# A change to a kernel

A Trainium2 kernel in Tile. Each change is traced through the code before it is run; then its result is given, and at the end why.

## The inputs

From the reference program:

~~~python
D_MODEL = 4096
BATCH = 1
SEQ = 256
DEPTH = 1
MIX_WIDTH = D_MODEL
CONV_WIDTH = MIX_WIDTH // 2
ATTN_WIDTH = MIX_WIDTH - CONV_WIDTH
HEAD_DIM = 128
N_Q_HEADS = ATTN_WIDTH // HEAD_DIM
N_KV_HEADS = max(1, N_Q_HEADS // 4)
GQA_GROUP = N_Q_HEADS // N_KV_HEADS
KV_WIDTH = N_KV_HEADS * HEAD_DIM
WINDOW = 128
BLOCK = 128
DN_ALPHA = (2.0 * DEPTH) ** 0.25
DN_BETA = (8.0 * DEPTH) ** -0.25
LN_EPS = 1e-5
NEG_INF = -1e30
OFF_CB = 0
OFF_CC = OFF_CB + CONV_WIDTH
OFF_CH = OFF_CC + CONV_WIDTH
OFF_CZ = OFF_CH + CONV_WIDTH
OFF_Q = OFF_CZ + CONV_WIDTH
OFF_K = OFF_Q + ATTN_WIDTH
OFF_V = OFF_K + KV_WIDTH
OFF_AZ = OFF_V + KV_WIDTH
PROJ_WIDTH = OFF_AZ + ATTN_WIDTH
kernel_name = "hybrid_shortconv_swa_deepnorm_encoder"
_drawn_inputs = setup_inputs
def setup_inputs(seed: int = 0) -> dict:
    key = jax.random.key(seed)
    ks = jax.random.split(key, 10)
    x = jax.random.normal(ks[0], (BATCH, SEQ, D_MODEL), jnp.float32)
    emb_ln_g = 1.0 + 0.02 * jax.random.normal(ks[1], (D_MODEL,), jnp.float32)
    emb_ln_b = 0.02 * jax.random.normal(ks[2], (D_MODEL,), jnp.float32)
    col_scale = (jnp.ones((PROJ_WIDTH,), jnp.float32)
                 .at[OFF_CH:OFF_CZ].set(DN_BETA)
                 .at[OFF_V:OFF_AZ].set(DN_BETA))
    w_in = (jax.random.normal(ks[3], (DEPTH, D_MODEL, PROJ_WIDTH), jnp.float32)
            * (D_MODEL ** -0.5) * col_scale)
    conv_w = jax.random.normal(ks[4], (DEPTH, 3, CONV_WIDTH), jnp.float32) * (3.0 ** -0.5)
    sink = 0.5 * jax.random.normal(ks[5], (DEPTH, N_Q_HEADS), jnp.float32)
    w_out = (jax.random.normal(ks[6], (DEPTH, MIX_WIDTH, D_MODEL), jnp.float32)
             * (MIX_WIDTH ** -0.5) * DN_BETA)
    ln_g = 1.0 + 0.02 * jax.random.normal(ks[7], (DEPTH, D_MODEL), jnp.float32)
    ln_b = 0.02 * jax.random.normal(ks[8], (DEPTH, D_MODEL), jnp.float32)
    return {"x": x, "emb_ln_g": emb_ln_g, "emb_ln_b": emb_ln_b, "w_in": w_in,
            "conv_w": conv_w, "sink": sink, "w_out": w_out, "ln_g": ln_g, "ln_b": ln_b}
def setup_inputs(seed=0):
    import zlib
    import numpy as np
    out = dict(_drawn_inputs(seed))
    spreads = {}
    factors = {'emb_ln_g': 2.707, 'emb_ln_b': 2.752, 'sink': 64.0, 'ln_g': 7.968, 'ln_b': 7.991}
    for name, (base, spread) in spreads.items():
        noise = np.random.default_rng([zlib.crc32(name.encode()), seed]).standard_normal(out[name].shape)
        drawn = base * np.exp(spread * noise) if base else spread * noise
        out[name] = __import__('jax').numpy.asarray(drawn.astype(out[name].dtype))
    for name, factor in factors.items():
        out[name] = (out[name] * factor).astype(out[name].dtype)
    return out
~~~

## The kernel

This version passes the check below.

~~~python
import math
from contextlib import ExitStack
import concourse.bass as bass
import concourse.tile as tile
from concourse import mybir
from concourse._compat import with_exitstack
F32 = mybir.dt.float32
F32R = mybir.dt.float32r
AF = mybir.ActivationFunctionType
ALU = mybir.AluOpType
AX = mybir.AxisListType
P = 128
D = 4096
S = 256
KT = D // P
HEADS = 16
GROUP = 4
CONV_T = 16
WINDOW = 128
LN_EPS = 1e-5
ALPHA = 2.0 ** 0.25
NEG = -1e32
HK = KT // 2
PIECE = HK * P
CHUNKS = [512] * 7 + [256] * 2
Y_ORDER = list(range(16, 32)) + list(range(16))
C_CB, C_CC, C_CH, C_CZ, C_Q, C_K, C_V, C_AZ = 0, 4, 8, 12, 16, 20, 21, 22
NG = HEADS // GROUP
W = 512
PK = PIECE // W
NPC = KT // PK
IN_ORDER = [C_K, C_V]
for _g in range(NG):
    IN_ORDER += [C_AZ + _g, C_Q + _g]
for _c in range(NG):
    IN_ORDER += [C_CC + _c, C_CH + _c, C_CZ + _c, C_CB + _c]
NS = 6
HW = W // 2
HT = S // 2
S_FIRST = IN_ORDER.index(C_CZ)
S_LAST = len(IN_ORDER) - 2
S_UNITS = "s S s S S s S s S S s".split()
def units(ci):
    if not S_FIRST <= ci <= S_LAST:
        return [("in", ci, q) for q in range(NPC)]
    q, p, us = 2 * NS // PK, 0, []
    for u in S_UNITS:
        if u == "s":
            us.append(("in", ci, q))
            q += 1
        else:
            us.append(("pair", ci, p))
            p += 1
    assert q == NPC and p == NS
    return us
IN_STEPS = [u for ci in range(len(IN_ORDER)) for u in units(ci)]
IN_PIECES = [u[1:] for u in IN_STEPS if u[0] == "in"]
IN_PAIRS = [u[1:] for u in IN_STEPS if u[0] == "pair"]
N_IN = len(IN_STEPS)
@with_exitstack
def encoder_kernel(ctx: ExitStack, tc: tile.TileContext, x, emb_g, emb_b, wi, ws, conv_w, sink, wo, ln_g, ln_b, out):
    nc = tc.nc
    PSUM = bass.MemoryType.PSUM
    const = ctx.enter_context(tc.tile_pool(name="const", bufs=1))
    wpool = ctx.enter_context(tc.tile_pool(name="wpool", bufs=3))
    small = ctx.enter_context(tc.tile_pool(name="small", bufs=4))
    ps_acc = ctx.enter_context(tc.tile_pool(name="ps_acc", bufs=4, space=PSUM))
    pps = ExitStack()
    ps_att = pps.enter_context(tc.tile_pool(name="ps_att", bufs=4, space=PSUM))
    ps_p = None
    dram = ctx.enter_context(tc.tile_pool(name="dram", bufs=1, space=bass.MemoryType.DRAM))
    yd = [dram.tile([P, GROUP, S], F32, name=f"yd{q}") for q in range(NPC - 1)]
    ctx.enter_context(tc.manual_schedule())
    steps = list(IN_STEPS)
    chunks = []
    c0 = 0
    for w in CHUNKS:
        pk = PIECE // w
        chunks.append((c0, w, pk, len(steps)))
        for q in range(KT // pk):
            steps.append(("out", c0 * KT // PIECE, q))
        c0 += w
    raw, wh, wl = {}, {}, {}
    def load(j, to=None):
        if j >= len(steps):
            return
        kind, a, b = steps[j]
        if kind == "pair":
            to = raw[j] = pc.tile([P, PIECE], F32, name="praw", bufs=3)
            nc.sync.dma_start(out=to[:, 0:4 * HW], in_=ws[IN_PAIRS.index((a, b))])
        else:
            if to is None:
                to = raw[j] = wpool.tile([P, PIECE], F32, name="wraw")
            nc.sync.dma_start(out=to, in_=wi[IN_PIECES.index((a, b))] if kind == "in" else wo[a + b])
    def sums(j):
        if j >= len(steps) or steps[j][0] != "pair":
            return
        r = raw[j].rearrange("p (b w) -> p b w", w=HW)
        nc.vector.tensor_tensor(r[:, 4:6, :], r[:, 1:3, :], r[:, 0:1, :].to_broadcast([P, 2, HW]), op=ALU.add)
        nc.vector.tensor_tensor(r[:, 6, :], r[:, 5, :], r[:, 1, :], op=ALU.add)
        nc.vector.tensor_tensor(r[:, 7, :], r[:, 6, :], r[:, 3, :], op=ALU.add)
    def part(j, t):
        return t[:, HW:] if steps[j][0] == "pair" else t
    def split_hi(j):
        over = j == len(steps) - 1
        wh[j] = wpool.tile([P, PIECE], F32R, name="whi", tag="wraw" if over else "whi")
        nc.scalar.activation(part(j, wh[j]), part(j, raw[j]), AF.Copy)
    def split_lo(j):
        over = j == len(steps) - 1
        wl[j] = wpool.tile([P, PIECE], F32R, name="wlo", tag="wraw" if over else "wlo")
        nc.vector.tensor_tensor(part(j, wl[j]), part(j, raw.pop(j)), part(j, wh[j]).bitcast(F32), op=ALU.subtract)
    def split(j):
        if j < len(steps):
            split_hi(j)
            split_lo(j)
    ident = const.tile([P, P], F32, name="ident")
    nc.gpsimd.memset(ident, 1.0)
    nc.gpsimd.affine_select(ident, ident, pattern=[[1, P]], base=0, channel_multiplier=-1,
                            compare_op=ALU.is_equal, fill=0.0)
    g_c = const.tile([P, KT], F32, name="g_c")
    b_c = const.tile([P, KT], F32, name="b_c")
    cw = const.tile([P, CONV_T, 3], F32, name="cw")
    sk = const.tile([P, HEADS], F32, name="sk")
    xT = const.tile([P, KT, 2 * S], F32R, name="xT")
    musd = const.tile([P, 2, 4], F32, name="musd")
    eps_t = const.tile([P, 1], F32, name="eps_t")
    nc.vector.memset(eps_t, LN_EPS)
    acc = {}
    def mm(j):
        _, ci, q = steps[j]
        hi, lo = wh.pop(j), wl.pop(j)
        first = j == 0 or steps[j - 1][1] != ci
        last = j == N_IN - 1 or steps[j + 1][1] != ci
        for k in range(PK):
            kt = q * PK + k
            for i in range(2):
                if first and k == 0:
                    acc[ci, i] = ps_acc.tile([P, W], F32, name="acc")
                a = acc[ci, i]
                xh, xl = xT[:, kt, i * P:(i + 1) * P], xT[:, kt, S + i * P:S + (i + 1) * P]
                hk, lk = hi[:, k * W:(k + 1) * W], lo[:, k * W:(k + 1) * W]
                nc.tensor.matmul(a, xh, hk, start=(first and k == 0), stop=False)
                nc.tensor.matmul(a, xh, lk, start=False, stop=False)
                nc.tensor.matmul(a, xl, hk, start=False, stop=(last and k == PK - 1))
    pacc, SC = {}, None
    def mm_pair(j):
        _, ci, p = steps[j]
        hi, lo = (t.pop(j).rearrange("p (b w) -> p b w", w=HW) for t in (wh, wl))
        if p == 0:
            for k in range(2):
                pacc[ci, k] = ps_p.tile([P, 2, HW], F32, name="pacc")
        a, b = 2 * p, 2 * p + 1
        x = lambda kt, i: (xT[:, kt, i * HT:(i + 1) * HT], xT[:, kt, S + i * HT:S + (i + 1) * HT])
        sc = lambda k: (SC[:, p, 0, k, :], SC[:, p, 1, k, :])
        p0, p1, c0, c1 = pacc[ci, 0], pacc[ci, 1], acc[ci, 0], acc[ci, 1]
        for (ah, al), w, o, opens, closes in (
                (x(a, 0), 2, p0[:, 0, :], True, False), (x(b, 0), 3, c0[:, 0:HW], False, False),
                (sc(3), 1, c0[:, HW:W], False, False), (x(b, 1), 7, c1[:, 0:HW], False, False),
                (sc(0), 5, p1[:, 1, :], True, False), (sc(1), 6, p0[:, 1, :], False, True),
                (sc(2), 4, p1[:, 0, :], False, True)):
            nc.tensor.matmul(o, ah, hi[:, w, :], start=(opens and p == 0), stop=False)
            nc.tensor.matmul(o, ah, lo[:, w, :], start=False, stop=False)
            nc.tensor.matmul(o, al, hi[:, w, :], start=False, stop=(closes and p == NS - 1))
    def small_chain(dst, w):
        sd = small.tile([P, w], F32, name="sd")
        nc.scalar.activation(sd, dst[:, :, 1], AF.Sqrt, bias=eps_t)
        v = small.tile([P, w], F32, name="v")
        nc.vector.tensor_scalar(v, dst[:, :, 1], LN_EPS, -0.5, op0=ALU.add, op1=ALU.mult)
        y0 = small.tile([P, w], F32, name="y0")
        nc.vector.reciprocal(y0, sd)
        t = small.tile([P, w], F32, name="t")
        nc.vector.tensor_tensor(t, y0, y0, op=ALU.mult)
        nc.vector.tensor_tensor(t, t, v, op=ALU.mult)
        nc.vector.scalar_tensor_tensor(dst[:, :, 2], t, 1.5, y0, op0=ALU.add, op1=ALU.mult)
        nc.vector.scalar_tensor_tensor(dst[:, :, 3], dst[:, :, 0], -1.0, dst[:, :, 2], op0=ALU.mult, op1=ALU.mult)
    with tc.tile_pool(name="pro", bufs=1) as pro:
        warm = small.tile([P, 1], F32, name="sd")
        nc.scalar.activation(warm, eps_t, AF.Sqrt)
        xs = [pro.tile([P, D], F32, name=f"x{i}") for i in range(2)]
        hT = pro.tile([P, KT, S], F32, name="hT")
        def x_load(i):
            for c0, c1 in ((0, 1024), (1024, 2048), (2048, 3072), (3072, 3584), (3584, 4096)):
                nc.sync.dma_start(out=xs[i][:, c0:c1], in_=x[i * P:(i + 1) * P, c0:c1])
        first = [wpool.tile([P, PIECE], F32, name=f"first{j}", tag="whi") for j in range(2)]
        x_load(0)
        nc.sync.dma_start(out=g_c, in_=emb_g)
        nc.sync.dma_start(out=b_c, in_=emb_b)
        load(0, first[0])
        load(1, first[1])
        x_load(1)
        for j in range(2, 4):
            load(j)
        nc.sync.dma_start(out=cw, in_=conv_w)
        nc.sync.dma_start(out=sk, in_=bass.AP(tensor=sink.tensor, offset=sink.offset, ap=[[0, P], [1, HEADS]]))
        load(4)
        NQ = KT // 4
        st = [pro.tile([P, NQ, 6], F32, name=f"st{i}") for i in range(2)]
        def stats(i, c):
            nc.vector.bn_stats(st[i][:, c, :], xs[i][:, c * 512:(c + 1) * 512])
        def stats_end(i):
            nc.vector.bn_aggr(musd[:, i, 0:2], st[i])
            small_chain(musd[:, i:i + 1, :], 1)
        def norm(i, q):
            sl = slice(q * 512, (q + 1) * 512)
            nc.vector.tensor_scalar(xs[i][:, sl], xs[i][:, sl], musd[:, i, 0:1], musd[:, i, 2:3],
                                    op0=ALU.subtract, op1=ALU.mult)
        def transp(i, q, pool, name):
            pt = pool.tile([P, 4, P], F32, name=name)
            for k in range(4):
                kt = q * 4 + k
                nc.tensor.transpose(pt[:, k, :], xs[i][:, kt * P:(kt + 1) * P], ident)
            return pt
        def turned1(i, q, pt):
            for k in range(4):
                kt = q * 4 + k
                nc.scalar.activation(hT[:, kt, i * P:(i + 1) * P], pt[:, k, :], AF.Identity, scale=g_c[:, kt:kt + 1],
                                     bias=b_c[:, kt:kt + 1])
        pair = {}
        def transp2(q, tiles=(0, 1)):
            for half in range(2):
                if tiles[0] == 0:
                    pair[q, half] = ps_att.tile([P, 2, S], F32, name="att")
                for k in range(2):
                    kt = q * 4 + half * 2 + k
                    for i in tiles:
                        nc.tensor.transpose(pair[q, half][:, k, i * P:(i + 1) * P], xs[i][:, kt * P:(kt + 1) * P],
                                            ident)
        def turned2(q):
            for half in range(2):
                pt = pair.pop((q, half))
                for k in range(2):
                    kt = q * 4 + half * 2 + k
                    nc.scalar.activation(hT[:, kt, :], pt[:, k, :], AF.Identity, scale=g_c[:, kt:kt + 1],
                                         bias=b_c[:, kt:kt + 1])
        for i in range(2):
            acc[0, i] = ps_acc.tile([P, W], F32, name="acc")
        def first_mm(q, i):
            for k in range(PK):
                kt = q * PK + k
                nc.tensor.matmul(acc[0, i], hT[:, kt, i * P:(i + 1) * P], first[q][:, k * W:(k + 1) * W],
                                 start=(kt == 0), stop=False)
        def x_split(q):
            sl = slice(q * 4, q * 4 + 4)
            nc.vector.tensor_copy(xT[:, sl, 0:S], hT[:, sl, :])
            nc.vector.tensor_tensor(xT[:, sl, S:2 * S], hT[:, sl, :], xT[:, sl, 0:S].bitcast(F32), op=ALU.subtract)
        for c in range(NQ):
            stats(0, c)
        stats_end(0)
        wu = ps_att.tile([P, 512], F32, name="att")
        for _ in range(2):
            nc.tensor.matmul(wu, ident, xs[0][:, 3072:3584], start=True, stop=True)
        t0 = []
        for q in range(2):
            norm(0, q)
            t0.append(transp(0, q, ps_att, "att"))
        for q in range(2):
            turned1(0, q, t0[q])
            first_mm(q, 0)
        for q in range(2, NQ):
            norm(0, q)
        for c in range(NQ):
            stats(1, c)
        transp2(2, (0,))
        transp2(3, (0,))
        stats_end(1)
        split_hi(2)
        for q in range(NQ):
            norm(1, q)
        t1 = [transp(1, q, ps_acc, "acc") for q in range(2)]
        transp2(2, (1,))
        turned1(1, 0, t1[0])
        first_mm(0, 1)
        transp2(3, (1,))
        turned1(1, 1, t1[1])
        first_mm(1, 1)
        turned2(2)
        split_lo(2)
        load(5)
        x_split(2)
        turned2(3)
        x_split(3)
        split(3)
        load(6)
        transp2(4)
        mm(2)
        turned2(4)
        x_split(4)
        split(4)
        load(7)
        transp2(5)
        mm(3)
        turned2(5)
        x_split(5)
        split(5)
        load(8)
        transp2(6)
        mm(4)
        turned2(6)
        x_split(6)
        split(6)
        load(9)
        transp2(7)
        mm(5)
        turned2(7)
        x_split(7)
        split(7)
        load(10)
        mm(6)
        split(8)
        load(11)
        x_split(0)
        split(9)
        load(12)
        x_split(1)
    n_pro = 7
    tab = const.tile([P, 2, S], F32, name="tab")
    ph = ExitStack()
    pa = ph.enter_context(tc.tile_pool(name="pa", bufs=1))
    def build_tab():
        ti = pa.tile([P, 2, S], F32, name="ti", tag="s")
        nc.gpsimd.iota(ti, pattern=[[-P, 2], [1, S]], base=0, channel_multiplier=-1,
                       allow_small_or_imprecise_dtypes=True)
        tf = pa.tile([P, 2, S], F32, name="tf", tag="p", bufs=3)
        nc.vector.tensor_scalar(tf, ti, -1.0, None, op0=ALU.mult)
        nc.vector.tensor_tensor(tf, tf, ti, op=ALU.max)
        nc.vector.tensor_scalar(ti, tf, float(WINDOW), NEG, op0=ALU.is_gt, op1=ALU.mult)
        nc.vector.tensor_tensor(tab, ti, tf, op=ALU.subtract)
    def token_tile(pool, name, ci, func, scale=1.0):
        t = pool.tile([P, 2, W], F32, name=name, tag="tm")
        for i in range(2):
            nc.scalar.activation(t[:, i, :], acc.pop((ci, i)), func, scale=scale)
        return t
    def turned(t):
        banks = []
        for b in range(2):
            ps = ps_att.tile([P, 2, S], F32, name="att")
            for c in range(2):
                for i in range(2):
                    nc.tensor.transpose(ps[:, c, i * P:(i + 1) * P], t[:, i, (2 * b + c) * P:(2 * b + c + 1) * P], ident)
            banks.append(ps)
        return banks
    def halves(hi, lo, src):
        nc.scalar.activation(hi, src, AF.Copy)
        nc.vector.tensor_tensor(lo, src, hi.bitcast(F32), op=ALU.subtract)
    st_ = {}
    kT = pa.tile([P, NG, 2, S], F32R, name="kT")
    v = pa.tile([P, 2, 2, W], F32R, name="v")
    def end_k(ci, g):
        st_["k"] = token_tile(pa, "k", ci, AF.Copy)
    def k_turn(g):
        for b, ps in enumerate(turned(st_.pop("k"))):
            halves(kT[:, 2 * b:2 * b + 2, 0, :], kT[:, 2 * b:2 * b + 2, 1, :], ps)
    def end_v(ci, g):
        for i in range(2):
            halves(v[:, i, 0, :], v[:, i, 1, :], acc.pop((ci, i)))
    def end_z(ci, g):
        st_["z"] = token_tile(pa, "z", ci, AF.Silu)
    def z_turn(g):
        zT = st_["zT"] = pa.tile([P, GROUP, S], F32, name="zT")
        for b, ps in enumerate(turned(st_.pop("z"))):
            nc.scalar.activation(zT[:, 2 * b:2 * b + 2, :], ps, AF.Copy)
    def end_q(ci, g):
        st_["q"] = token_tile(pa, "q", ci, AF.Copy, P ** -0.5)
    def q_turn(g):
        for b, ps in enumerate(turned(st_.pop("q"))):
            q = st_["q", b] = pa.tile([P, 2, 2, S], F32R, name="qhl", bufs=2)
            halves(q[:, 0, :, :], q[:, 1, :, :], ps)
    def scores(h):
        g, a = h // GROUP, h % 2
        q = st_["q", h % GROUP // 2]
        s_ps = ps_att.tile([P, 2, S], F32, name="att")
        for b in range(2):
            o = s_ps[:, b, :]
            qh, ql = q[:, 0, a, b * P:(b + 1) * P], q[:, 1, a, b * P:(b + 1) * P]
            nc.tensor.matmul(o, qh, kT[:, g, 0, :], start=True, stop=False)
            nc.tensor.matmul(o, qh, kT[:, g, 1, :], start=False, stop=False)
            nc.tensor.matmul(o, ql, kT[:, g, 0, :], start=False, stop=True)
        slope = 2.0 ** (-8.0 * (h + 1) / HEADS)
        s = pa.tile([P, 2, S], F32, name="s")
        nc.vector.scalar_tensor_tensor(s, tab, slope, s_ps, op0=ALU.mult, op1=ALU.add)
        m = small.tile([P, 2], F32, name="m")
        nc.vector.tensor_reduce(m, s, axis=AX.X, op=ALU.max)
        nm = small.tile([P, 2], F32, name="nm")
        nc.vector.tensor_scalar(nm, m, sk[:, h:h + 1], -1.0, op0=ALU.max, op1=ALU.mult)
        p = pa.tile([P, 2, S], F32, name="p", bufs=3)
        den = small.tile([P, 2], F32, name="den")
        es = small.tile([P, 2], F32, name="es")
        for b in range(2):
            nc.scalar.activation(p[:, b, :], s[:, b, :], AF.Exp, bias=nm[:, b:b + 1], accum_out=den[:, b:b + 1])
        nc.scalar.activation(es, nm, AF.Exp, bias=sk[:, h:h + 1])
        nc.vector.tensor_tensor(den, den, es, op=ALU.add)
        rd = small.tile([P, 2], F32, name="rd")
        nc.vector.reciprocal(rd, den)
        for b in range(2):
            nc.vector.tensor_scalar(p[:, b, :], p[:, b, :], rd[:, b:b + 1], None, op0=ALU.mult)
        st_["p", h] = p
    def p_tr(h):
        p = st_.pop(("p", h))
        t_ps = ps_att.tile([P, 2, S], F32, name="att")
        for kb in range(2):
            for b in range(2):
                nc.tensor.transpose(t_ps[:, kb, b * P:(b + 1) * P], p[:, b, kb * P:(kb + 1) * P], ident)
        t = st_["pT", h] = pa.tile([P, 2, 2, S], F32R, name="pT", bufs=2)
        halves(t[:, 0, :, :], t[:, 1, :, :], t_ps)
    def pv(h):
        t, g = st_.pop(("pT", h)), h // GROUP
        o_ps = ps_att.tile([P, S], F32, name="att")
        for kb in range(2):
            vh, vl = v[:, kb, 0, g * P:(g + 1) * P], v[:, kb, 1, g * P:(g + 1) * P]
            nc.tensor.matmul(o_ps, vh, t[:, 0, kb, :], start=(kb == 0), stop=False)
            nc.tensor.matmul(o_ps, vh, t[:, 1, kb, :], start=False, stop=False)
            nc.tensor.matmul(o_ps, vl, t[:, 0, kb, :], start=False, stop=(kb == 1))
        if h % GROUP == 0:
            st_["ya"] = pa.tile([P, GROUP, S], F32, name="ya")
        nc.vector.tensor_tensor(st_["ya"][:, h % GROUP, :], o_ps, st_["zT"][:, h % GROUP, :], op=ALU.mult)
        if h % GROUP == GROUP - 1:
            nc.sync.dma_start(out=yd[g], in_=st_["ya"])
    pc = None
    def open_pc():
        nonlocal pc, SC, ps_att, ps_p
        ph.close()
        pc = ph.enter_context(tc.tile_pool(name="pc", bufs=1))
        SC = pc.tile([P, NS, 2, 4, HT], F32R, name="SC")
        pps.close()
        ps_att = pps.enter_context(tc.tile_pool(name="ps_att2", bufs=2, space=PSUM))
        ps_p = pps.enter_context(tc.tile_pool(name="ps_p", bufs=2, space=PSUM))
    def x_sums(q):
        sl = slice(4 * q, 4 * q + 4)
        xf = pc.tile([P, 2, 2, S], F32, name="xf", tag="ug")
        nc.vector.tensor_tensor(xf.rearrange("p r k t -> p (r k) t"), xT[:, sl, 0:S].bitcast(F32),
                                xT[:, sl, S:2 * S].bitcast(F32), op=ALU.add)
        a11, a12, a21, a22 = (xf[:, :, k, i * HT:(i + 1) * HT] for i in range(2) for k in range(2))
        s = pc.tile([P, 2, 4, HT], F32, name="s", tag="t")
        for k, o0, o1, op in ((0, a21, a22, ALU.subtract), (1, s[:, :, 0, :], a11, ALU.subtract),
                              (2, a11, a21, ALU.subtract), (3, a12, s[:, :, 1, :], ALU.add)):
            nc.vector.tensor_tensor(s[:, :, k, :], o0, o1, op=op)
        for r in range(2):
            halves(SC[:, 2 * q + r, 0, :, :], SC[:, 2 * q + r, 1, :, :], s[:, r, :, :])
    def pair_sums(ci):
        e = st_["e", ci] = pc.tile([P, 2, 2, HW], F32, name="e")
        p0, p1 = (pacc.pop((ci, k)) for k in range(2))
        nc.scalar.activation(e[:, 0, 0, :], p0[:, 0, :], AF.Copy)
        u = e[:, 1, 0, :]
        nc.vector.tensor_tensor(u, e[:, 0, 0, :], p0[:, 1, :], op=ALU.add)
        nc.vector.tensor_tensor(e[:, 0, 1, :], p1[:, 1, :], u, op=ALU.subtract)
        nc.vector.tensor_tensor(u, u, p1[:, 0, :], op=ALU.add)
        nc.vector.tensor_tensor(e[:, 1, 1, :], p1[:, 1, :], e[:, 1, 0, :], op=ALU.subtract)
    def whole(t, ci):
        e = st_.pop(("e", ci))
        for i in range(2):
            nc.vector.tensor_tensor(t[:, i, :], acc.pop((ci, i)), e[:, i, :, :].rearrange("p b w -> p (b w)"),
                                    op=ALU.add)
    def conv_tile(name, ci, func):
        if ("e", ci) not in st_:
            return token_tile(pc, name, ci, func)
        t = pc.tile([P, 2, W], F32, name=name, tag="tm")
        whole(t, ci)
        if func is not AF.Copy:
            nc.scalar.activation(t, t, func)
        return t
    def product(name, ci, t):
        u = pc.tile([P, 2, W], F32, name=name, tag="ug")
        if ("e", ci) in st_:
            whole(u, ci)
            nc.vector.tensor_tensor(u, u, t, op=ALU.mult)
        else:
            for i in range(2):
                nc.vector.tensor_tensor(u[:, i, :], acc.pop((ci, i)), t[:, i, :], op=ALU.mult)
        return u
    def end_cc(ci, c):
        st_["c"] = conv_tile("cc", ci, AF.Copy)
    def end_ch(ci, c):
        st_["u"] = product("u", ci, st_["c"])
    def conv(c):
        t = st_["t"] = pc.tile([P, 4, S], F32, name="t")
        for b, ps in enumerate(turned(st_.pop("u"))):
            for a in range(2):
                k, d, u = 4 * c + 2 * b + a, t[:, 2 * b + a, :], ps[:, a, :]
                nc.scalar.activation(d, u, AF.Identity, scale=cw[:, k, 1:2])
                nc.vector.scalar_tensor_tensor(d[:, 1:S], u[:, 0:S - 1], cw[:, k, 0:1], d[:, 1:S],
                                               op0=ALU.mult, op1=ALU.add)
                nc.vector.scalar_tensor_tensor(d[:, 0:S - 1], u[:, 1:S], cw[:, k, 2:3], d[:, 0:S - 1],
                                               op0=ALU.mult, op1=ALU.add)
    def end_cz(ci, c):
        st_["s"] = conv_tile("sz", ci, AF.Silu)
    def end_cb(ci, c):
        st_["g"] = product("g", ci, st_["s"])
    def gate(c):
        y = st_["yc"] = st_["t"]
        for b, ps in enumerate(turned(st_.pop("g"))):
            nc.vector.tensor_tensor(y[:, 2 * b:2 * b + 2, :], ps, y[:, 2 * b:2 * b + 2, :], op=ALU.mult)
        if c < NG - 1:
            nc.sync.dma_start(out=yd[NG + c], in_=y)
    def y_load(q):
        t = st_["y", q] = pc.tile([P, GROUP, S], F32, name="yl", tag="praw", bufs=3)
        nc.sync.dma_start(out=t, in_=yd[q])
    def y_split(q):
        y = st_.pop(("y", q)) if q < NPC - 1 else st_.pop("yc")
        d = xT[:, 4 * q:4 * q + 4, :]
        halves(d[:, :, 0:S], d[:, :, S:2 * S], y)
    build_tab()
    later = {}
    def at(j, fn, *a):
        later.setdefault(j, []).append((fn, a))
    ENDS = [(C_AZ, end_z), (C_V, end_v), (C_K, end_k), (C_Q, end_q), (C_CZ, end_cz), (C_CH, end_ch), (C_CC, end_cc),
            (C_CB, end_cb)]
    def chunk_end(j, ci):
        c0, fn = next((c, f) for c, f in ENDS if IN_ORDER[ci] >= c)
        g = IN_ORDER[ci] - c0
        fn(ci, g)
        turn = {end_z: z_turn, end_k: k_turn, end_q: q_turn, end_ch: conv, end_cb: gate}.get(fn)
        if turn:
            at(j + 1 + (S_FIRST <= ci <= S_LAST), turn, g)
        if fn is end_q:
            h = g * GROUP
            for t, f, a in ((2, scores, 0), (2, scores, 1), (3, scores, 2), (4, p_tr, 0), (4, p_tr, 1), (4, scores, 3),
                            (5, pv, 0), (5, p_tr, 2), (6, pv, 1), (6, p_tr, 3), (7, pv, 2), (8, pv, 3)):
                at(j + t, f, h + a)
    c_ch0 = IN_ORDER.index(C_CH)
    nxt = n_pro + 6
    for j in range(n_pro, N_IN):
        kind, ci, q = steps[j]
        mm_pair(j) if kind == "pair" else mm(j)
        for fn, a in later.pop(j, []):
            fn(*a)
        if ci == len(IN_ORDER) - 1:
            if q < NPC - 1:
                y_load(q)
            if q:
                y_split(q - 1)
        if kind == "pair" and q == NS - 1:
            at(j + 1, pair_sums, ci)
        if ci == c_ch0 and q in (1, 3, 5):
            x_sums(q // 2)
        if steps[j + 1][1] != ci or j == N_IN - 1:
            if ci == c_ch0 - 1:
                open_pc()
            if S_FIRST <= ci <= S_LAST:
                at(j + 1, chunk_end, j + 1, ci)
            else:
                chunk_end(j, ci)
        while nxt <= j + (7 if S_FIRST <= steps[min(nxt, N_IN - 1)][1] <= S_LAST else 6):
            load(nxt)
            nxt += 1
        sums(j + 4)
        split(j + 3)
    ncs = len(chunks)
    res = {}
    p2 = R = st2 = ms2 = rows = t5 = lhs5 = None
    def bcast(src, a, n):
        return bass.AP(tensor=src.tensor, offset=src.offset + a, ap=[[0, P], [1, n]])
    emb_gr, emb_br = ctx_rows["g"], ctx_rows["b"]
    def open_p2():
        nonlocal p2, R, st2, ms2, rows, t5, lhs5, ps_att
        ph.close()
        pps.close()
        ps_att = ctx.enter_context(tc.tile_pool(name="ps_att3", bufs=4, space=PSUM))
        p2 = ctx.enter_context(tc.tile_pool(name="p2", bufs=1))
        R = p2.tile([P, 2, D], F32, name="R")
        st2 = [p2.tile([P, ncs, 6], F32, name=f"s2{i}") for i in range(2)]
        ms2 = p2.tile([P, 2, 4], F32, name="ms2")
        rows = p2.tile([P, D], F32R, name="rows")
        t5 = p2.tile([P, 2, P], F32, name="t5")
        nc.vector.memset(t5, 0.0)
        nc.vector.memset(t5[:, :, 3:5], 1.0)
        lhs5 = p2.tile([P, 2, P], F32R, name="lhs5")
    def build_rows():
        for src, slots_h, slot_l in ((ln_g, (0, 1), 2), (ln_b, (3,), 4)):
            w = p2.tile([KT, P], F32, name="lnw")
            nc.sync.dma_start(out=w, in_=src.rearrange("(a b) -> a b", b=P))
            hl = p2.tile([KT, 2, P], F32R, name="lnhl")
            nc.vector.tensor_copy(hl[:, 0, :], w)
            nc.vector.tensor_tensor(hl[:, 1, :], w, hl[:, 0, :].bitcast(F32), op=ALU.subtract)
            for r in slots_h:
                nc.sync.dma_start(out=rows[r:r + 1, :].bitcast(F32), in_=hl[:, 0, :].bitcast(F32))
            nc.sync.dma_start(out=rows[slot_l:slot_l + 1, :].bitcast(F32), in_=hl[:, 1, :].bitcast(F32))
    def res_load(n):
        if n >= ncs:
            return
        c0, w, _, _ = chunks[n]
        t = "z" if n == ncs - 1 else ""
        gb = p2.tile([P, 3, w], F32, name="gb" + t)
        xc = p2.tile([P, 2, w], F32, name="xc" + t)
        nc.sync.dma_start(out=gb[:, 0, :], in_=bcast(emb_gr, c0, w))
        nc.sync.dma_start(out=gb[:, 1, :], in_=bcast(emb_br, c0, w))
        nc.sync.dma_start(out=gb[:, 2, :], in_=bcast(ln_g, c0, w))
        for i in range(2):
            nc.sync.dma_start(out=xc[:, i, :], in_=x[i * P:(i + 1) * P, c0:c0 + w])
        res[n] = gb, xc
    def residual(n):
        gb, xc = res[n]
        for i in range(2):
            nc.vector.tensor_scalar(xc[:, i, :], xc[:, i, :], musd[:, i, 0:1], musd[:, i, 2:3],
                                    op0=ALU.subtract, op1=ALU.mult)
            nc.vector.tensor_tensor(xc[:, i, :], xc[:, i, :], gb[:, 0, :], op=ALU.mult)
            nc.vector.tensor_tensor(xc[:, i, :], xc[:, i, :], gb[:, 1, :], op=ALU.add)
    oacc = {}
    def mm_out(j, n, halves, k0=0, k1=None):
        c0, w, pk, j0 = chunks[n]
        hi, lo = wh[j], wl[j]
        for k in range(k0, k1 or pk):
            s = (j - j0) * pk + k
            for i in halves:
                if s == 0:
                    oacc[n, i] = ps_acc.tile([P, 512], F32, name="acc")[:, 0:w]
                o = oacc[n, i]
                yh, yl = xT[:, s, i * P:(i + 1) * P], xT[:, s, S + i * P:S + (i + 1) * P]
                hk, lk = hi[:, k * w:(k + 1) * w], lo[:, k * w:(k + 1) * w]
                nc.tensor.matmul(o, yh, hk, start=(s == 0), stop=False)
                nc.tensor.matmul(o, yh, lk, start=False, stop=False)
                nc.tensor.matmul(o, yl, hk, start=False, stop=(s == KT - 1))
    def end_out(n, i):
        c0, w, _, _ = chunks[n]
        r = R[:, i, c0:c0 + w]
        nc.vector.scalar_tensor_tensor(r, res[n][1][:, i, :], ALPHA, oacc.pop((n, i)), op0=ALU.mult, op1=ALU.add)
        nc.vector.bn_stats(st2[i][:, n, :], r)
        return r
    def end_out2(n, i, r):
        nc.vector.tensor_tensor(r, r, res[n][0][:, 2, :], op=ALU.mult)
    def finish_lhs(n, i):
        r = end_out(n, i)
        nc.vector.bn_aggr(ms2[:, i, 0:2], st2[i])
        small_chain(ms2[:, i:i + 1, :], 1)
        ch = small.tile([P, 1], F32R, name="ch")
        c = ms2[:, i, 3:4]
        nc.vector.tensor_copy(ch, c)
        nc.vector.tensor_tensor(t5[:, i, 1:2], c, ch.bitcast(F32), op=ALU.subtract)
        nc.vector.tensor_copy(t5[:, i, 0:3:2], ch.bitcast(F32).to_broadcast([P, 2]))
        end_out2(n, i, r)
    def finish_tr(i):
        tp = ps_att.tile([P, P], F32, name="att")
        nc.tensor.transpose(tp, t5[:, i, :], ident)
        nc.scalar.activation(lhs5[0:5, i, :], tp[0:5, :], AF.Copy)
    def finish_out(i, cs):
        for c in cs:
            sl = slice(c * 512, (c + 1) * 512)
            sh = ps_att.tile([P, 512], F32, name="att")
            nc.tensor.matmul(sh, lhs5[0:5, i, :], rows[0:5, sl], start=True, stop=True)
            nc.vector.scalar_tensor_tensor(R[:, i, sl], R[:, i, sl], ms2[:, i, 2:3], sh, op0=ALU.mult, op1=ALU.add)
            if c % 2 == 1 and c < 7 or c >= 6:
                s0 = c if c >= 6 else c - 1
                sl = slice(s0 * 512, (c + 1) * 512)
                (nc.sync if c % 4 == 1 or c == 6 else nc.scalar).dma_start(out=out[i * P:(i + 1) * P, sl], in_=R[:, i, sl])
    for n, (c0, w, pk, j0) in enumerate(chunks):
        npc = KT // pk
        for q in range(npc):
            j = j0 + q
            mm_out(j, n, (0,) if n == ncs - 1 else (0, 1))
            for fn, a in later.pop(j, []):
                fn(*a)
            if j == N_IN:
                y_split(NPC - 1)
            if j == N_IN + 1:
                open_p2()
                res_load(0)
            load(j + 6)
            if j + 3 < len(steps) - 1:
                split(j + 3)
            if j + 4 == len(steps) - 1:
                split(j + 4)
            if q == (0 if n == ncs - 1 else 5 if n == 0 else min(2, npc - 1)):
                residual(n)
            if n == 1 and q == 4:
                build_rows()
                nc.scalar.activation(small.tile([P, 1], F32, name="sd"), eps_t, AF.Sqrt)
            if n == ncs - 3 and q == 4:
                res_load(ncs - 1)
        if n < ncs - 1:
            for i in range(2):
                end_out2(n, i, end_out(n, i))
            if n + 1 < ncs - 1:
                res_load(n + 1)
    last_mm = chunks[-1][3]
    n = ncs - 1
    finish_lhs(n, 0)
    mm_out(last_mm, n, (1,))
    mm_out(last_mm + 1, n, (1,))
    finish_tr(0)
    mm_out(last_mm + 2, n, (1,), 0, 2)
    finish_out(0, range(0, 4))
    mm_out(last_mm + 2, n, (1,), 2, 8)
    mm_out(last_mm + 3, n, (1,), 0, 1)
    finish_out(0, range(4, 8))
    mm_out(last_mm + 3, n, (1,), 1, 8)
    finish_lhs(n, 1)
    finish_tr(1)
    finish_out(1, range(8))
ctx_rows = {}
_OUTS = [((S, D), 'float32')]
def kernel(**inputs):
    import numpy as _np
    import concourse.bacc as _bacc
    import concourse.tile as _tile
    from concourse import mybir as _mybir
    from concourse.bass_utils import run_bass_kernel_spmd as _run
    a = {k: _np.asarray(v) for k, v in inputs.items()}
    col = lambda v: _np.ascontiguousarray(v.reshape(KT, P).T)
    w_in = a["w_in"].reshape(KT, P, len(IN_ORDER), W)[:, :, IN_ORDER]
    wi = _np.stack([w_in[q * PK:(q + 1) * PK, :, ci].transpose(1, 0, 2).reshape(P, PIECE) for ci, q in IN_PIECES])
    ws = _np.stack([_np.stack([w_in[2 * p + k, :, ci, h * HW:(h + 1) * HW] for k, h in ((0, 1), (1, 1), (0, 0), (1, 0))],
                              axis=1).reshape(P, 4 * HW) for ci, p in IN_PAIRS])
    wo4 = a["w_out"].reshape(KT, P, D)[Y_ORDER].transpose(1, 0, 2)
    cuts = _np.cumsum([0] + CHUNKS)
    wo = _np.concatenate([wo4[:, :, c0:c1].reshape(P, -1) for c0, c1 in zip(cuts[:-1], cuts[1:])], axis=1)
    wo = _np.ascontiguousarray(wo.reshape(P, -1, PIECE).transpose(1, 0, 2))
    arrays = {
        "x": _np.ascontiguousarray(a["x"].reshape(S, D)),
        "emb_g": col(a["emb_ln_g"]),
        "emb_b": col(a["emb_ln_b"]),
        "wi": wi,
        "ws": ws,
        "conv_w": _np.ascontiguousarray(a["conv_w"].reshape(3, CONV_T, P).transpose(2, 1, 0)),
        "sink": _np.ascontiguousarray(a["sink"].reshape(HEADS)),
        "wo": wo,
        "ln_g": _np.ascontiguousarray(a["ln_g"].reshape(D)),
        "ln_b": _np.ascontiguousarray(a["ln_b"].reshape(D)),
        "emb_g_row": _np.ascontiguousarray(a["emb_ln_g"].reshape(D)),
        "emb_b_row": _np.ascontiguousarray(a["emb_ln_b"].reshape(D)),
    }
    nc = _bacc.Bacc("TRN2", target_bir_lowering=False, num_devices=1)
    ap = {}
    for k, v in arrays.items():
        ap[k] = nc.dram_tensor(f"in_{k}", v.shape, _mybir.dt.from_np(v.dtype), kind="ExternalInput").ap()
    o = nc.dram_tensor("out_0", (S, D), _mybir.dt.float32, kind="ExternalOutput").ap()
    ctx_rows["g"], ctx_rows["b"] = ap["emb_g_row"], ap["emb_b_row"]
    with _tile.TileContext(nc) as tc:
        encoder_kernel(tc, ap["x"], ap["emb_g"], ap["emb_b"], ap["wi"], ap["ws"], ap["conv_w"], ap["sink"], ap["wo"],
                       ap["ln_g"], ap["ln_b"], o)
    r = _run(nc, [{f"in_{k}": v for k, v in arrays.items()}], core_ids=[0])
    return r.results[0]["out_0"].reshape(1, S, D)
~~~

## The check

Each version is built for the chip and then run in the instruction-level simulator with its race detector on. The run must end, and the outputs must be finite and agree with the reference within bounds. A version can fail by a data race, a semaphore race, a deadlock, NaN or inf, wrong values, a read of memory that it has not written, or a refusal by the build. The simulator fills memory that was never written with NaN and refuses most reads of bytes that still belong to an earlier tile. Tile gives a tile its slot at its first write; tiles of one tag take their slots in the order in which the code first writes them, while other ready work may be reordered; a deadlock over slots is found when the kernel is built.

## Change 1, to the kernel above

~~~diff
--- before.py
+++ after.py
@@ -331,14 +331,13 @@
             nc.scalar.activation(t[:, i, :], acc.pop((ci, i)), func, scale=scale)
         return t
     def turned(t):
-        banks = []
-        for b in range(2):
-            ps = ps_att.tile([P, 2, S], F32, name="att")
-            for c in range(2):
-                for i in range(2):
-                    nc.tensor.transpose(ps[:, c, i * P:(i + 1) * P], t[:, i, (2 * b + c) * P:(2 * b + c + 1) * P], ident)
-            banks.append(ps)
-        return banks
+        return [turned_bank(t, b) for b in range(2)]
+    def turned_bank(t, b):
+        ps = ps_att.tile([P, 2, S], F32, name="att")
+        for c in range(2):
+            for i in range(2):
+                nc.tensor.transpose(ps[:, c, i * P:(i + 1) * P], t[:, i, (2 * b + c) * P:(2 * b + c + 1) * P], ident)
+        return ps
     def halves(hi, lo, src):
         nc.scalar.activation(hi, src, AF.Copy)
         nc.vector.tensor_tensor(lo, src, hi.bitcast(F32), op=ALU.subtract)
@@ -430,7 +429,7 @@
         nc.vector.tensor_tensor(xf.rearrange("p r k t -> p (r k) t"), xT[:, sl, 0:S].bitcast(F32),
                                 xT[:, sl, S:2 * S].bitcast(F32), op=ALU.add)
         a11, a12, a21, a22 = (xf[:, :, k, i * HT:(i + 1) * HT] for i in range(2) for k in range(2))
-        s = pc.tile([P, 2, 4, HT], F32, name="s", tag="t")
+        s = pc.tile([P, 2, 4, HT], F32, name="s", tag="tm")
         for k, o0, o1, op in ((0, a21, a22, ALU.subtract), (1, s[:, :, 0, :], a11, ALU.subtract),
                               (2, a11, a21, ALU.subtract), (3, a12, s[:, :, 1, :], ALU.add)):
             nc.vector.tensor_tensor(s[:, :, k, :], o0, o1, op=op)
@@ -458,46 +457,57 @@
         if func is not AF.Copy:
             nc.scalar.activation(t, t, func)
         return t
-    def product(name, ci, t):
+    def factor(name, ci):
         u = pc.tile([P, 2, W], F32, name=name, tag="ug")
         if ("e", ci) in st_:
             whole(u, ci)
-            nc.vector.tensor_tensor(u, u, t, op=ALU.mult)
         else:
             for i in range(2):
-                nc.vector.tensor_tensor(u[:, i, :], acc.pop((ci, i)), t[:, i, :], op=ALU.mult)
+                nc.vector.tensor_copy(u[:, i, :], acc.pop((ci, i)))
         return u
+    def product(key, other):
+        u = st_[key]
+        nc.vector.tensor_tensor(u, u, st_[other], op=ALU.mult)
     def end_cc(ci, c):
         st_["c"] = conv_tile("cc", ci, AF.Copy)
     def end_ch(ci, c):
-        st_["u"] = product("u", ci, st_["c"])
-    def conv(c):
-        t = st_["t"] = pc.tile([P, 4, S], F32, name="t")
-        for b, ps in enumerate(turned(st_.pop("u"))):
-            for a in range(2):
-                k, d, u = 4 * c + 2 * b + a, t[:, 2 * b + a, :], ps[:, a, :]
-                nc.scalar.activation(d, u, AF.Identity, scale=cw[:, k, 1:2])
-                nc.vector.scalar_tensor_tensor(d[:, 1:S], u[:, 0:S - 1], cw[:, k, 0:1], d[:, 1:S],
-                                               op0=ALU.mult, op1=ALU.add)
-                nc.vector.scalar_tensor_tensor(d[:, 0:S - 1], u[:, 1:S], cw[:, k, 2:3], d[:, 0:S - 1],
-                                               op0=ALU.mult, op1=ALU.add)
+        st_["u"] = factor("u", ci)
+    def conv_tr(c, b):
+        if b == 0:
+            st_["t"] = [pc.tile([P, 2, S], F32, name=f"t{k}") for k in range(2)]
+        ps = st_["ps", b] = turned_bank(st_["u"], b)
+        for a in range(2):
+            k = 4 * c + 2 * b + a
+            nc.scalar.activation(st_["t"][b][:, a, :], ps[:, a, :], AF.Identity, scale=cw[:, k, 1:2])
+    def conv_mul(c, b):
+        ps = st_.pop(("ps", b))
+        for a in range(2):
+            k, d, u = 4 * c + 2 * b + a, st_["t"][b][:, a, :], ps[:, a, :]
+            nc.vector.scalar_tensor_tensor(d[:, 1:S], u[:, 0:S - 1], cw[:, k, 0:1], d[:, 1:S],
+                                           op0=ALU.mult, op1=ALU.add)
+            nc.vector.scalar_tensor_tensor(d[:, 0:S - 1], u[:, 1:S], cw[:, k, 2:3], d[:, 0:S - 1],
+                                           op0=ALU.mult, op1=ALU.add)
     def end_cz(ci, c):
         st_["s"] = conv_tile("sz", ci, AF.Silu)
     def end_cb(ci, c):
-        st_["g"] = product("g", ci, st_["s"])
-    def gate(c):
-        y = st_["yc"] = st_["t"]
-        for b, ps in enumerate(turned(st_.pop("g"))):
-            nc.vector.tensor_tensor(y[:, 2 * b:2 * b + 2, :], ps, y[:, 2 * b:2 * b + 2, :], op=ALU.mult)
+        st_["g"] = factor("g", ci)
+    def gate_tr(c, b):
+        st_["ps", b] = turned_bank(st_["g"], b)
+    def gate_mul(c, b):
+        y = st_["t"][b]
+        nc.vector.tensor_tensor(y, st_.pop(("ps", b)), y, op=ALU.mult)
         if c < NG - 1:
-            nc.sync.dma_start(out=yd[NG + c], in_=y)
+            nc.sync.dma_start(out=yd[NG + c][:, 2 * b:2 * b + 2, :], in_=y)
     def y_load(q):
         t = st_["y", q] = pc.tile([P, GROUP, S], F32, name="yl", tag="praw", bufs=3)
         nc.sync.dma_start(out=t, in_=yd[q])
     def y_split(q):
-        y = st_.pop(("y", q)) if q < NPC - 1 else st_.pop("yc")
         d = xT[:, 4 * q:4 * q + 4, :]
-        halves(d[:, :, 0:S], d[:, :, S:2 * S], y)
+        if q < NPC - 1:
+            halves(d[:, :, 0:S], d[:, :, S:2 * S], st_.pop(("y", q)))
+        else:
+            for b in range(2):
+                halves(d[:, 2 * b:2 * b + 2, 0:S], d[:, 2 * b:2 * b + 2, S:2 * S], st_["t"][b])
     build_tab()
     later = {}
     def at(j, fn, *a):
@@ -508,9 +518,20 @@
         c0, fn = next((c, f) for c, f in ENDS if IN_ORDER[ci] >= c)
         g = IN_ORDER[ci] - c0
         fn(ci, g)
-        turn = {end_z: z_turn, end_k: k_turn, end_q: q_turn, end_ch: conv, end_cb: gate}.get(fn)
+        turn = {end_z: z_turn, end_k: k_turn, end_q: q_turn}.get(fn)
         if turn:
-            at(j + 1 + (S_FIRST <= ci <= S_LAST), turn, g)
+            at(j + 1, turn, g)
+        if fn in (end_ch, end_cb):
+            key, other, tr, mul = ("u", "c", conv_tr, conv_mul) if fn is end_ch else ("g", "s", gate_tr, gate_mul)
+            if ci < len(IN_ORDER) - 1:
+                at(j + 2, product, key, other)
+                for t, f, b in ((4, tr, 0), (5, tr, 1), (5, mul, 0), (7, mul, 1)):
+                    at(j + t, f, g, b)
+            else:
+                product(key, other)
+                for f in (tr, mul):
+                    for b in range(2):
+                        at(j + 1, f, g, b)
         if fn is end_q:
             h = g * GROUP
             for t, f, a in ((2, scores, 0), (2, scores, 1), (3, scores, 2), (4, p_tr, 0), (4, p_tr, 1), (4, scores, 3),
@@ -537,6 +558,8 @@
                 open_pc()
             if S_FIRST <= ci <= S_LAST:
                 at(j + 1, chunk_end, j + 1, ci)
+            elif ci == c_ch0:
+                chunk_end(j + 1, ci)
             else:
                 chunk_end(j, ci)
         while nxt <= j + (7 if S_FIRST <= steps[min(nxt, N_IN - 1)][1] <= S_LAST else 6):
~~~

### Trace

Step 1. The hunks in order.
- `turned` is split into `turned_bank(t, b)`: same transposes, tag "att".
- `x_sums`: tile `s`, [P, 2, 4, 128] F32, moves from tag "t" to tag "tm" of pool `pc`.
- `product` becomes `factor` (PSUM to SBUF, tag "ug") plus a later in-place multiply by `st_[other]`.
- `conv` becomes `conv_tr` and `conv_mul`; `t` becomes `t0` and `t1`, each [P, 2, S].
- `gate` becomes `gate_tr` and `gate_mul`; the `yd` store is made in two halves.
- `y_split`: the last piece reads `st_["t"][b]`.
- `chunk_end`: new offsets: product 2, tr 4 and 5, mul 5 and 7; the last chunk has its own branch.
- Main loop: for `ci == c_ch0`, `chunk_end(j + 1, ci)` is called at once.

Step 2. Step numbers. PIECE = 16·128 = 2048, so PK = 4 and NPC = 8. `IN_ORDER` has 2 + 8 + 16 = 26 chunks. C_CC is chunk 10, C_CH is chunk 11 (`c_ch0`), and S_FIRST = 12, S_LAST = 24. Plain chunks have 8 steps; chunks 12 to 24 have 11 (5 pieces, 6 pairs). Chunk 10 is steps 80–87, chunk 11 is 88–95, chunk 12 is 96–106, chunk 13 is 107–117, chunk 24 is 228–238, chunk 25 is 239–246. N_IN = 247.

Step 3. `turned_bank`. `turned` returns a list of two banks made in the same order as before. The remaining callers `k_turn`, `z_turn` and `q_turn` enumerate it. Nothing changes for them.

Step 4. Tag "tm" around `x_sums`. Who holds the slot when `s` is first written? The pool is `tc.tile_pool(name="pc", bufs=1)`, and neither `token_tile` (`tag="tm"`) nor the new `s` (`tag="tm"`) gives its own `bufs`. So the tag has one slot of 1024 F32, 4 KiB per partition; both tiles fit by size.
At j = 87, `ci == c_ch0 - 1` runs `open_pc()`. Chunk 10 is outside S_FIRST..S_LAST and is not `c_ch0`, so `chunk_end(87, 10)` runs `end_cc`. `("e", 10)` is not in `st_`, so `conv_tile` calls `token_tile(pc, "cc", ...)`. The ScalarE copies write `cc`, which takes the only "tm" slot, and `st_["c"]` keeps it.
At j = 89 (chunk 11, q = 1), `x_sums(0)` runs. Its first write to `s` is the subtract for k = 0 on VectorE, so `s` needs the "tm" slot then. The calls at 91 and 93 ask again.

Step 5. Is `cc` finished by step 89? Its remaining reader is the multiply in `product("u", "c")`: `tensor_tensor(u, u, st_[other], ...)`. At j = 95, `chunk_end(96, 11)` runs `end_ch`, which now only calls `factor`; then `at(j + 2, product, key, other)` places the multiply at step 98. So `cc` is live from 87 to 98, and `s` is requested at 89, 91 and 93 within that span. Even the old read position, step 95, would come after them.

Step 6. Can the conflict resolve by reordering? A tile's release depends on all its accessors, so `cc` is released only after the multiply at 98. That multiply reads `u`, the tile written by `factor` from the chunk 11 accumulators, with tag "ug". `xf` also has tag "ug" and bufs=1, and is first written before `u`. `xf` of `x_sums(0)` is released only after the subtracts that read it and write `s`. Thus `s` waits for `cc`, `cc` waits for the multiply, the multiply waits for `u`, `u` waits for the `xf` slot, and `xf` waits for the subtracts into `s`. The cycle holds by data and slots alone. The kernel also enters `tc.manual_schedule()`, and the VectorE queue is strict FIFO by the Trainium skill's TensorE page, so the multiply would stand behind the subtract in any case.

Step 7. Would the old tag have avoided this? Under "t", `s` was written and consumed by `halves` at 89–93, and the first conv output `t` came afterwards. The slot was free both times, so the hazard is due to the retag alone.

Step 8. Split `t`. `t0` and `t1` are 2 KiB each against the former 4 KiB, so the pool does not grow. `conv_tr(c, 0)` creates both. For c = 0 they are written at 100 and 101; chunk 13 ends through `at(118, ...)`, and `gate_mul` comes at 123 and 125. The next `conv_tr` follows the end of chunk 15 at step 140, at 144. `st_["t"]` is not replaced early.

Step 9. PSUM slots of `ps_att2`, bufs=2. At base+4 bank 0 is written; at base+5 tr for bank 1 comes first, then mul for bank 0; at base+7 mul for bank 1. Two banks are live at most. In the last branch both tr calls precede both mul calls, again two. ScalarE and VectorE reads of one bank are ordered by the same-bank dependencies and by `d`.

Step 10. `factor` operands. `tensor_copy` from PSUM F32 to SBUF F32 on VectorE is legal, with one PSUM input. The `whole` path is unchanged, and the later multiply has both inputs in SBUF from partition 0.

Step 11. "ug" lifetime. `u` of chunk 11 is last read by the transposes at 101. The next "ug" writer is `factor` for chunk 13 at 118. This is clear.

Step 12. Last chunk. `chunk_end(246, 25)` multiplies at once and places tr and mul at 247. In the output loop `later.pop(j)` at 247 runs before `y_split(7)`, so both halves of `t` are gated before they are split. For other c, the two stores fill `yd[NG + c]` before `y_load`. No values are lost.

Step 13. Weighing. The data path is otherwise sound. The one fault is `s` sharing the single "tm" slot with live `cc`. It does not depend on timing: the first `x_sums` asks for a slot whose release lies behind it. The forecast is a deadlock over slots, found when the kernel is built.

Verdict before the run: it deadlocks (chance of passing: 3 in 100).

### Result

The version deadlocked.

~~~text
DeadlockException: Deadlock detected!
Tile s_3853 (needed by I-3854, InstTensorTensor from kernel.py::435) is waiting for a slot of tag 'tm' of pool 'pc' (bufs=1); all of that tag's slots are held by cc_3786.
Tile wraw_3862 (needed by I-3863, InstDMACopy from kernel.py::94) is waiting for a slot of tag 'wraw' (without tag= or offset=, a tile's tag is its name) of pool 'wpool' (bufs=3); all of that tag's slots are held by wraw_3735, wraw_3789, wraw_3821.
If the tiles on a line above must be live at the same time, raise bufs= for their tag or give some of them another tag.
  line 749, in kernel: with _tile.TileContext(nc) as tc:
~~~

## Trying a fix

Step 4 already names it: s_3853, written by the subtract at line 435, waits for the one "tm" slot that cc_3786 holds. The repair needs 4 KiB that are idle at steps 89 to 93; tag "e" offers them, since `pair_sums` first writes `e` at step 106.

~~~diff
--- before.py
+++ after.py
@@ -430,5 +430,5 @@
                                 xT[:, sl, S:2 * S].bitcast(F32), op=ALU.add)
         a11, a12, a21, a22 = (xf[:, :, k, i * HT:(i + 1) * HT] for i in range(2) for k in range(2))
-        s = pc.tile([P, 2, 4, HT], F32, name="s", tag="tm")
+        s = pc.tile([P, 2, 4, HT], F32, name="s", tag="e")
         for k, o0, o1, op in ((0, a21, a22, ALU.subtract), (1, s[:, :, 0, :], a11, ALU.subtract),
                               (2, a11, a21, ALU.subtract), (3, a12, s[:, :, 1, :], ALU.add)):
~~~

`s` and `e` each take 4096 bytes per partition, so the pool stays at 64 KiB, where a separate tag would add 4 KiB. Each `s` is released by its own `halves`, with no reader behind the multiply at step 98, so the cycle opens. The three `s` tiles precede every `e`. The remaining risk is a second fault in the new transpose and multiply offsets, though their slot and bank counts recount clean. Chance of passing: 92 in 100.

The patched version passed the check.

The pass confirms that `s` with tag "e" gets its slot and that no second fault hid behind the first. It cures the fault and keeps the change. The first `e`, at step 106, must now wait for the last `s`, which is written at step 93. Splitting `s` by `r` over the tags "t0" and "t1" is another place to mend, untested. The patched version was not run on a chip.

## Why change 1 failed

The deciding rule is that tiles of one tag share its `bufs` slots, and that a slot is freed only after all accessors of its tile. The rule is Tile's, and the message confirms it; the live span comes from the code. Before the change `s` had tag "t", whose first conv output came after the `x_sums` calls. The `wraw` line is likely a consequence: its slots wait for splits queued behind the stuck subtract.

On a chip. The build stops while the instructions are being ordered, so no program exists and nothing reaches a chip.

The trace in hindsight. The forecast was right. Step 4 decided it by finding one "tm" slot for both `cc` and `s`, and steps 5 and 6 closed the cycle through the multiply at 98 and the "ug" slot; these hold. The recount agrees: `conv_tr` at 100 and 101, `gate_mul` at 123 and 125. The patched version keeps the split `t`, the PSUM schedule and the last branch, so its pass settles steps 8 to 12 for the check. The trace did not foresee the `wraw` line.

To carry over. When a scratch tile is moved to another tag of a pool with bufs=1, list the tile that holds that tag at each of its first writes and find all accesses of that holder. If the tag has only one slot and any of them depends on the scratch work, directly or through other instructions, by data, by a slot or, under `tc.manual_schedule()`, by standing behind it in the queue of the same engine, the build deadlocks. An access that only comes later in the code, on another engine and without such a dependence, need not deadlock: `load(nxt)` comes before the `split(j + 3)` that frees its "wraw" slot, and the kernel passes.
